# A change to a kernel

A Trainium2 kernel in raw Bass. Each change is traced through the code before it is run; then its result is given, and at the end why.

## The inputs

From the reference program:

~~~python
D_MODEL = 1024
BATCH = 1
SEQ = 256
DEPTH = 2
HEAD_DIM = 128
A_HEADS = D_MODEL // HEAD_DIM
B_HEADS = D_MODEL // HEAD_DIM
HGRN_CHUNK = 64
MOBA_BLOCK = 256
MOBA_TOPK = 3
MOBA_QCHUNK = 16
D_FF = ((8 * D_MODEL // 3 + 255) // 256) * 256
N_EXPERTS = 8
MOE_TOPK = 2
D_FF_EXPERT = 7 * D_MODEL // 2
N_A = DEPTH // 2
N_B = DEPTH - N_A
N_DENSE = (DEPTH + 1) // 2
N_MOE = DEPTH // 2
EPS = 1e-6
kernel_name = "yoco_hgrn2_moba_moe_trunk"
_drawn_inputs = setup_inputs
def setup_inputs(seed: int = 0) -> dict:
    key = jax.random.key(seed)
    ks = jax.random.split(key, 20)
    f32 = jnp.float32
    def dense(k, shape, fan_in):
        return jax.random.normal(k, shape, f32) * (fan_in ** -0.5)
    def gain(k, shape):
        return 1.0 + 0.02 * jax.random.normal(k, shape, f32)
    D = D_MODEL
    return {
        "x": jax.random.normal(ks[0], (BATCH, SEQ, D), f32),
        "attn_norm": gain(ks[1], (DEPTH, D)),
        "ffn_norm": gain(ks[2], (DEPTH, D)),
        "hgrn_w_in": dense(ks[3], (N_A, D, 4 * D), D),
        "hgrn_lb_logits": jax.random.normal(ks[4], (N_A, D), f32),
        "hgrn_out_norm": gain(ks[5], (N_A, D)),
        "hgrn_w_o": dense(ks[6], (N_A, D, D), D),
        "kv_norm": gain(ks[7], (D,)),
        "w_kv": dense(ks[8], (D, 2 * D), D),
        "moba_w_q": dense(ks[9], (N_B, D, D), D),
        "moba_w_o": dense(ks[10], (N_B, D, D), D),
        "ffn_w_gu": dense(ks[11], (N_DENSE, D, 2 * D_FF), D),
        "ffn_w_down": dense(ks[12], (N_DENSE, D_FF, D), D_FF),
        "moe_router": dense(ks[13], (N_MOE, D, N_EXPERTS), D),
        "moe_w_gu": dense(ks[14], (N_MOE, N_EXPERTS, D, 2 * D_FF_EXPERT), D),
        "moe_w_down": dense(ks[15], (N_MOE, N_EXPERTS, D_FF_EXPERT, D), D_FF_EXPERT),
        "final_norm": gain(ks[16], (D,)),
    }
def setup_inputs(seed=0):
    import zlib
    import numpy as np
    out = dict(_drawn_inputs(seed))
    spreads = {}
    factors = {}
    for name, (base, spread) in spreads.items():
        noise = np.random.default_rng([zlib.crc32(name.encode()), seed]).standard_normal(out[name].shape)
        drawn = base * np.exp(spread * noise) if base else spread * noise
        out[name] = __import__('jax').numpy.asarray(drawn.astype(out[name].dtype))
    for name, factor in factors.items():
        out[name] = (out[name] * factor).astype(out[name].dtype)
    return out
~~~

## The kernel

This version passes the check below. Parts that the changes do not touch are left out, as marked.

~~~python
from contextlib import ExitStack
import numpy as np
import concourse.bass as bass
from concourse import mybir
F32 = mybir.dt.float32
F32R = mybir.dt.float32r
I32 = mybir.dt.int32
U32 = mybir.dt.uint32
ACT = mybir.ActivationFunctionType
ALU = mybir.AluOpType
AX_X = mybir.AxisListType.X
P = 128
EPS = 1e-6
RAW_SLOTS = 6
SPLIT_SLOTS = 3
WARM = (10, 10, 4, 8, 8)
PANEL = 2048
def build_trunk(nc, x, attn_norm, ffn_norm, hgrn_w_in, hgrn_lb_logits, hgrn_out_norm, hgrn_w_o,
                kv_norm, w_kv, moba_w_q, moba_w_o, ffn_w_gu, ffn_w_down,
                moe_router, moe_w_gu, moe_w_down, final_norm, out):
    _, S, D = x.shape
    TT = S // P
    KT = D // P
    H = KT
    CH = 64
    NCH = S // CH
    F = ffn_w_down.shape[1]
    E = moe_w_gu.shape[1]
    FE = moe_w_down.shape[2]
    FG = F // 256
    EG = FE // 512
    SCALE = float(P) ** -0.5
    SLOPES = [2.0 ** (-8.0 * (h + 1) / H) for h in range(H)]
    assert hgrn_w_in.shape[0] == 1 and moba_w_q.shape[0] == 1 and S == 256 and H == 8 and TT == 2
    EXTRA = (2 * S - E) // P
    EXTRA = min(EXTRA, 2 * S // (P + 1))
    NPASS = E + EXTRA
    def halves(v):
        k = v.shape[1] // 2
        return [("k", v[:, 0:k, :]), ("k", v[:, k:2 * k, :])]
    def square(w, c0, kh):
        return halves(w[kh * 512:(kh + 1) * 512, c0:c0 + 512].rearrange("(k p) c -> p k c", p=P))
    dense = []
    for c0 in (D, D + 512, 2 * D, 2 * D + 512, 0, 512, 3 * D, 3 * D + 512):
        dense += [square(hgrn_w_in[0], c0, kh) for kh in range(2)]
    AT_WO = len(dense)
    for c0 in (0, 512):
        dense += [square(hgrn_w_o[0], c0, kh) for kh in range(2)]
    AT_FFN = len(dense)
    gu_view = ffn_w_gu[0].rearrange("(k p) (u f) -> p k u f", p=P, u=2)
    down_view = ffn_w_down[0].rearrange("(k p) c -> p k c", p=P)
    ffn_order = [("G", 0)]
    for j in range(1, FG):
        ffn_order += [("G", j), ("D", j - 1)]
    ffn_order += [("D", FG - 1)]
    ffn_panels = []
    for kind, j in ffn_order:
        if kind == "G":
            for kh in range(2):
                dense.append([("u", gu_view[:, 4 * kh:4 * kh + 4, u, j * 256:(j + 1) * 256]) for u in range(2)])
                ffn_panels.append((kind, j, kh))
        else:
            dense.append(halves(down_view[:, 2 * j:2 * j + 2, :]))
            ffn_panels.append((kind, j, 0))
    AT_Q = len(dense)
    for w, c0 in ((moba_w_q[0], 0), (w_kv, 0), (w_kv, D)):
        for c in (c0, c0 + 512):
            dense += [square(w, c, kh) for kh in range(2)]
    AT_KV = AT_Q + 4
    AT_V = AT_KV + 4
    AT_WO2 = len(dense)
    for c0 in (0, 512):
        dense += [square(moba_w_o[0], c0, kh) for kh in range(2)]
    MOE0 = len(dense)
    order = [("G", 0)]
    for j in range(1, EG):
        order += [("G", j), ("D", j - 1)]
    order += [("D", EG - 1)]
    moe_panels = [(k, j, m) for k, j in order for m in range(4 if k == "G" else 2)]
    NP = len(moe_panels)
    ffn_end = {(k, j): n + 1 for n, (k, j, _) in enumerate(ffn_panels)}
    moe_end = {(k, j): n + 1 for n, (k, j, _) in enumerate(moe_panels)}
    assert NP % RAW_SLOTS == 0 and NP % SPLIT_SLOTS == 0
    GR_IN, GR_WO = 0, 8
    GR_FFN = GR_WO + 2
    GR_Q = GR_FFN
    GR_WO2 = GR_Q + 6
    GROUPS = GR_WO2 + 2
    ctx = ExitStack()
    with ctx:
        def sb(name, shape, dt=F32):
            return ctx.enter_context(nc.sbuf_tensor(name, shape, dt))
        def sem(name):
            return ctx.enter_context(nc.semaphore(name))
        w_raw = sb("w_raw", [P, RAW_SLOTS, PANEL])
        w_hi = sb("w_hi", [P, SPLIT_SLOTS, PANEL], F32R)
        w_lo = sb("w_lo", [P, SPLIT_SLOTS, PANEL], F32R)
        h_hi = sb("h_hi", [P, KT, S], F32R)
        h_lo = sb("h_lo", [P, KT, S], F32R)
        a_hi = sb("a_hi", [P, 2, 512], F32R)
        a_lo = sb("a_lo", [P, 2, 512], F32R)
        x_res = sb("x_res", [P, TT, D])
        junk = sb("junk", [P, D])
        gu = junk[:].rearrange("p (n u f s) -> p n u f s", n=2, u=1, s=S)
        work = [sb(f"work{n}", [P, 2048]) for n in (0, 2, 3, 4, 5)]
        with nc.sbuf_tensor("work1", [P, 2048], F32) as work1, nc.sbuf_tensor("work6", [P, 2048], F32) as work6, \
                nc.sbuf_tensor("work7", [P, 2048], F32) as work7:
            work = [work[0], work1] + work[1:] + [work6, work7]
        rounded1, rounded6, rounded7 = (sb(f"rounded{n}", [P, 2048], F32R) for n in (1, 6, 7))
        qT, kT, zT, tT = work[0], work[1], work[2], work[3]
        v_tm, g_tm = work[4], work[5]
        xn = work[6]
        xn_hi, xn_lo = rounded7[:], rounded6[:]
        router_x = work[6]
        early_raw = [work[n][:] for n in (0, 2, 3, 4)]
        moe_gain = work[5][:, D:2 * D]
        final_gain = work[5][:, 0:D]
        y_hi, y_lo = rounded1[:, 0:D], rounded1[:, D:2 * D]
        bias = [work[2 + h // 5][:, 384 * (h % 5):384 * (h % 5) + 384] for h in range(H)]
        q_hi, q_lo = (w[:].rearrange("p (h s) -> p h s", h=H) for w in (rounded6, rounded7))
        probs = [work[5][:, 0:384], work[5][:, 512:896], junk[:, 0:384], junk[:, 512:896]]
        turned_p = [(work[7], work[6])[h // 5][:, 384 * (h % 5):384 * (h % 5) + 384] for h in range(H)]
        ident = sb("ident", [P, P])
        chunk_mask = sb("chunk_mask", [P, P])
        earlier = sb("earlier", [P, P])
        ones = sb("ones", [P, P])
        slot_id = sb("slot_id", [P, P])
        expert_id = sb("expert_id", [P, E])
        alibi = work[0][:, 0:3 * P]
        scan_keep = sb("scan_keep", [P, NCH, CH])
        gain_rows = sb("gain_rows", [6 * KT, P])
        gains = sb("gains", [P, 6 * KT])
        router = sb("router", [P, KT, E])
        sumsq = sb("sumsq", [P, 5, TT])
        mean_sq = sb("mean_sq", [P, 5, TT])
        std = sb("std", [P, 5, TT])
# ... lines 137 to 158 left out
        ps = ctx.enter_context(nc.psum_tensor("ps", [P, 8, 512], F32))
        CONSTS = 7
        GATES_AT = 12
# ... lines 162 to 164 left out
        hi_ready = sem("hi_ready")
        lo_ready = sem("lo_ready")
        panel_used = sem("panel_used")
        x_loaded = [sem("x_loaded0"), sem("x_loaded1")]
# ... lines 169 to 188 left out
        hi_done = sem("hi_done")
        lo_done = sem("lo_done")
        group_free = [sem("group_free0"), sem("group_free1")]
        sig_ready = sem("sig_ready")
# ... lines 193 to 252 left out
        m_gath = sem("m_gath")
        m_ghi = sem("m_ghi")
# ... lines 255 to 258 left out
        def heads(t):
            return t[:].rearrange("p (h s) -> p h s", h=H)
        def tokens(t):
            return t[:].rearrange("p (t d) -> p t d", t=TT)
        def chunks(t):
            return t[:].rearrange("p (n c) -> p n c", c=CH)
        def pair(g):
            return 4 + 2 * (g % 2)
        BEFORE_EARLY = MOE0 + SPLIT_SLOTS - 1 + RAW_SLOTS - 1
        EARLY = [MOE0 + SPLIT_SLOTS + 8 * n for n in range(len(early_raw))]
        def is_early(c, last):
            return last and c in EARLY
        def raw(c, last):
            return early_raw[EARLY.index(c)] if is_early(c, last) else w_raw[:, c % RAW_SLOTS, :]
        def landed(eng, c, passes=0, last=False):
            if is_early(c, last):
                eng.wait_ge(early_landed[EARLY.index(c)], 32)
            else:
                cycles = c // RAW_SLOTS + 1
                if last:
                    cycles -= sum(e < c and (c - e) % RAW_SLOTS == 0 for e in EARLY)
                eng.wait_ge(raw_landed[c % RAW_SLOTS], passes * (32 * (NP // RAW_SLOTS)) + 32 * cycles)
        def split_hi(act, c, passes=0, last=False):
            if last and c >= MOE0 + NP:
                return
            landed(act, c, passes, last)
            if c >= SPLIT_SLOTS:
                act.wait_ge(panel_used, passes * NP + c - SPLIT_SLOTS + 1)
            nc.scalar.activation(w_hi[:, c % SPLIT_SLOTS, :], raw(c, last), ACT.Copy).then_inc(hi_ready, 1)
        def split_lo(dve, c, passes=0, last=False):
            if last and c >= MOE0 + NP:
                return
            dve.wait_ge(hi_ready, passes * NP + c + 1)
            nc.vector.tensor_tensor(w_lo[:, c % SPLIT_SLOTS, :], raw(c, last),
                                    w_hi[:, c % SPLIT_SLOTS, :].bitcast(F32), ALU.subtract).then_inc(lo_ready, 1)
        def moe_gu(e, j, m):
            v = moe_w_gu[0, e].rearrange("(k p) (u f) -> p k u f", p=P, u=2)
            return [("u", v[:, 2 * m:2 * m + 2, u, j * 512:(j + 1) * 512]) for u in range(2)]
        def moe_down(e, j, m):
            v = moe_w_down[0, e].rearrange("(k p) c -> p k c", p=P)
            return halves(v[:, 4 * j + 2 * m:4 * j + 2 * m + 2, :])
        @block.sync
        def _(sp):
            def load(c, src, passes=0, last=False):
# ... lines 303 to 305 left out
                elif c >= RAW_SLOTS:
                    back = RAW_SLOTS
                    while is_early(c - back, last):
                        back += RAW_SLOTS
                    sp.wait_ge(lo_ready, passes * NP + c - back + 1)
                done = early_landed[EARLY.index(c)] if is_early(c, last) else raw_landed[c % RAW_SLOTS]
                for n, (cut, part) in enumerate(src):
# ... lines 313 to 323 left out
            def panel(c, e, passes, last=False):
                kind, j, m = moe_panels[c - MOE0]
                load(c, moe_gu(e, j, m) if kind == "G" else moe_down(e, j, m), passes, last)
            def expert(e, passes, last=False):
                for c in range(MOE0, MOE0 + NP):
                    if not is_early(c, last):
                        panel(c, e, passes, last)
                    if isinstance(passes, int) and c == BEFORE_EARLY:
                        for early in EARLY:
                            panel(early, E - 1, 0, True)
# ... lines 334 to 393 left out
        def _(act):
# ... lines 395 to 399 left out
            def norm_squares(n):
                for t in range(TT):
                    nc.scalar.activation(junk[:], x_res[:, t, :], ACT.Square,
                                         accum_out=sumsq[:, n, t:t + 1]).then_inc(sq_done, 1)
                    act.wait_ge(sq_done, TT * n + t + 1)
            def norm_root(n):
                act.wait_ge(ms_ready, n + 1)
                nc.scalar.activation(std[:, n, :], mean_sq[:, n, :], ACT.Sqrt).then_inc(std_ready, 1)
            def norm_stats(n):
                norm_squares(n)
                norm_root(n)
            def norm_hi(gain, tr, half, hi=h_hi):
                for b in (2 * half, 2 * half + 1):
                    act.wait_ge(tr_done, tr + b + 1)
                    for i in range(2):
                        ins = nc.scalar.activation(hi[:, 2 * b + i, :], ps[:, b, i * S:(i + 1) * S], ACT.Copy,
                                                   scale=gains[:, gain + 2 * b + i:gain + 2 * b + i + 1])
                    ins.then_inc(hi_done, 1)
            def tokens_out(c, g, i, to, norm):
                act.wait_ge(std_ready, norm + 1)
                act.wait_ge(diag_ready, norm + 1)
                act.wait_ge(panel_used, c + 1)
                for t in range(TT):
                    ins = nc.scalar.activation(tokens(to)[:, t, 512 * i:512 * i + 512], ps[:, pair(g) + t, :], ACT.Copy,
                                               scale=rstd[:, norm, t:t + 1])
                ins.then_inc(group_free[g % 2], 1)
# ... lines 426 to 437 left out
            def outputs_hi(b):
                for t in range(TT):
                    act.wait_ge(ot_done, 2 * b + t + 1)
                    for i in range(4):
                        k = 4 * b + i
                        ins = nc.scalar.activation(h_hi[:, k, t * P:(t + 1) * P], ps[:, 4 + 2 * b + t, i * P:(i + 1) * P], ACT.Copy,
                                                   scale=gains[:, GAIN_OUT + k:GAIN_OUT + k + 1])
                    ins.then_inc(ot_hi, 1)
# ... lines 446 to 521 left out
            def probabilities(h):
                act.wait_ge(max_ready, h + 1)
                p = probs[h % 4]
                for t in range(TT):
                    part = p[:, 0:P] if t == 0 else p[:, P:3 * P]
                    ins = nc.scalar.activation(part, part, ACT.Exp, bias=soft[:, h, 2 + t:3 + t], scale=SCALE,
                                               accum_out=soft[:, h, 4 + t:5 + t])
                ins.then_inc(exp_ready, 1)
            def turned_out(h):
                act.wait_ge(pt_done, h + 1)
                nc.scalar.activation(turned_p[h], ps[:, 2 + h % 2, 0:384], ACT.Copy).then_inc(pt_evac, 1)
            for c in range(AT_Q, AT_WO2):
# ... lines 534 to 541 left out
                if c in (AT_Q, AT_Q + 1):
                    act.wait_ge(lo_done, 12)
                    norm_hi(GAIN_KV, 8, c - AT_Q)
                if c in (AT_V + 1, AT_V + 3):
# ... lines 546 to 549 left out
            for h in range(H):
                act.wait_ge(ov_done, h + 1)
                nc.scalar.activation(h_hi[:, h, :], ps[:, 4 + h % 4, 0:S], ACT.Copy).then_inc(ov_hi, 1)
            split_hi(act, AT_WO2 - 1 + SPLIT_SLOTS)
            def router_tokens(half):
                for b in (2 * half, 2 * half + 1):
                    act.wait_ge(tr_done, 12 + b + 1)
                    for i in range(2):
                        k = 2 * b + i
                        ins = nc.scalar.activation(heads(router_x)[:, k, :], ps[:, b, i * S:(i + 1) * S], ACT.Copy,
                                                   scale=gains[:, GAIN_FFN1 + k:GAIN_FFN1 + k + 1])
                    ins.then_inc(hf_ready, 1)
            for c in range(AT_WO2, MOE0):
                if c == MOE0 - 2:
                    router_tokens(0)
                if c == MOE0 - 1:
                    router_tokens(1)
                    norm_root(3)
                split_hi(act, c + SPLIT_SLOTS)
            def gather_hi(passes):
                for b in range(2):
                    act.wait_ge(m_gath, 2 * passes + b + 1)
                    nc.scalar.activation(h_hi[:, 4 * b:4 * b + 4, 0:P],
                                         ps[:, (7, 2)[b], :].rearrange("p (k s) -> p k s", k=4), ACT.Copy).then_inc(m_ghi, 1)
            for t in range(TT):
# ... lines 575 to 578 left out
            def expert(p, last=False):
                def turned_hi(j):
                    act.wait_ge(m_turn, p * EG + j + 1)
                    act.wait_ge(panel_used, p * NP + MOE0 + (moe_end["D", j - 2] if j >= 2 else 0))
                    nc.scalar.activation(a_hi[:, j % 2, :], ps[:, 6, :], ACT.Copy).then_inc(m_ahi, 1)
                def gate(j, c):
                    act.wait_ge(panel_used, p * NP + MOE0 + c + 1)
                    if j >= 2:
                        act.wait_ge(m_turn, p * EG + j - 1)
                    nc.scalar.activation(junk[:, 512 * (j % 2):512 * (j % 2) + 512], ps[:, 2 * (j % 2), :],
                                         ACT.Silu).then_inc(m_silu, 1)
                for c, (kind, j, m) in enumerate(moe_panels):
                    if kind == "D" and j == EG - 2 and m == 0:
                        turned_hi(EG - 1)
                    if kind == "D" and j == EG - 1 and m == 0 and not last:
                        gather_hi(p + 1)
                    if c == NP - 1:
                        act.wait_ge(panel_used, p * NP + MOE0 + NP)
                        nc.scalar.activation(y_hi, ps[:, 4:6, :].rearrange("p b f -> p (b f)"), ACT.Copy).then_inc(m_yhi, 1)
                    if (kind, j, m) == ("G", EG - 1, 3):
                        gate(j, c)
                    split_hi(act, MOE0 + c + SPLIT_SLOTS, p, last)
                    if isinstance(p, int) and c == GATES_AT - 1:
                        act.wait_ge(gap_ready, 1)
                        nc.scalar.activation(route[:, :, 3, 0:1], route[:, :, 2, 0:1], ACT.Exp).then_inc(gate_exp, 1)
                    if kind == "G" and m == 1 and j >= 1:
                        turned_hi(j - 1)
                    if kind == "G" and m == 3:
                        if j < EG - 1:
                            gate(j, c)
                        if j == 2:
                            act.wait_ge(m_selturn, p + 1)
                            nc.scalar.activation(sel_T[:], ps[:, 7, 0:S], ACT.Copy).then_inc(m_selT, 1)
# ... lines 612 to 627 left out
        def _(dve):
            steps = [0]
            def link(ins):
                steps[0] += 1
                ins.then_inc(dve_step, 1)
                dve.wait_ge(dve_step, steps[0])
            def norm_mean(n):
                dve.wait_ge(sq_done, TT * n + TT)
                nc.vector.tensor_scalar(mean_sq[:, n, :], sumsq[:, n, :], 1.0 / D, EPS, ALU.mult, ALU.add).then_inc(ms_ready, 1)
            def norm_scale(n, ms=True):
                if ms:
                    norm_mean(n)
                dve.wait_ge(std_ready, n + 1)
                link(nc.vector.reciprocal(rstd[:, n, :], std[:, n, :]))
            def norm_row(n, bank=0, ms=True):
                norm_scale(n, ms)
                for t in range(TT):
                    ins = nc.vector.tensor_scalar(diag[:, t, :], ident[:], rstd[:, n, t:t + 1], None, ALU.mult)
                ins.then_inc(diag_ready, 1)
                dve.wait_ge(row_done, n + 1)
                nc.vector.tensor_copy(rms_row[:], ps[:, bank, 0:S]).then_inc(row_ready, 1)
                dve.wait_ge(row_ready, n + 1)
            def norm_lo(gain, done, half, hi=h_hi, lo=h_lo):
                for b in (2 * half, 2 * half + 1):
                    dve.wait_ge(hi_done, done + b + 1)
                    for i in range(2):
                        k = 2 * b + i
                        ins = nc.vector.scalar_tensor_tensor(lo[:, k, :], ps[:, b, i * S:(i + 1) * S],
                                                             gains[:, gain + k:gain + k + 1], hi[:, k, :].bitcast(F32),
                                                             ALU.mult, ALU.subtract)
                    ins.then_inc(lo_done, 1)
            def add_group(c, g, i):
                dve.wait_ge(panel_used, c + 1)
                for t in range(TT):
                    xs = x_res[:, t, 512 * i:512 * i + 512]
                    ins = nc.vector.tensor_tensor(xs, xs, ps[:, pair(g) + t, :], ALU.add)
                ins.then_inc(group_free[g % 2], 1)
            def features_out(c, g, i, to):
                dve.wait_ge(panel_used, c + 1)
                for b in range(2):
                    part = heads(to)[:, 4 * i + 2 * b:4 * i + 2 * b + 2, :]
                    ins = nc.vector.tensor_tensor(part, ps[:, pair(g) + b, :].rearrange("p (f s) -> p f s", s=S),
                                                  rms_row[:].unsqueeze(1).broadcast_to([P, 2, S]), ALU.mult)
                    if b == 0:
                        continue
                    ins.then_inc(group_free[g % 2], 1)
# ... lines 674 to 680 left out
            def by_head(a):
                return a.rearrange("p (h v) -> p h v", h=H)
            def carry(n):
                return alpha[:, :, n:n + 1].broadcast_to([P, H, P])
# ... lines 685 to 687 left out
            def keep_causal(t):
                dve.wait_ge(a_done, t + 1)
                for h in range(H):
                    ins = nc.vector.copy_predicated(tokens(tT)[:, t, h * P:(h + 1) * P], chunk_mask[:].bitcast(U32),
                                                    ps[:, 2 * t + h // 4, (h % 4) * P:(h % 4) * P + P])
                ins.then_inc(at_evac, 1)
# ... lines 694 to 754 left out
            def outputs_lo(b):
                for t in range(TT):
                    dve.wait_ge(ot_hi, 2 * b + t + 1)
                    for i in range(4):
                        k = 4 * b + i
                        ins = nc.vector.scalar_tensor_tensor(h_lo[:, k, t * P:(t + 1) * P], ps[:, 4 + 2 * b + t, i * P:(i + 1) * P],
                                                             gains[:, GAIN_OUT + k:GAIN_OUT + k + 1],
                                                             h_hi[:, k, t * P:(t + 1) * P].bitcast(F32), ALU.mult, ALU.subtract)
                    ins.then_inc(ot_lo, 1)
            for b in range(2):
# ... lines 765 to 821 left out
            def biased(h):
                p = probs[h % 4]
                dve.wait_ge(sc_done, h + 1)
                if h >= 4:
                    dve.wait_ge(pt_done, h - 3)
                for t, part in enumerate((slice(0, P), slice(P, 3 * P))):
                    ins = nc.vector.tensor_tensor_reduce(p[:, part], ps[:, h % 2, part], bias[h][:, part], 1.0, -3e38,
                                                         ALU.add, ALU.max, soft[:, h, t:t + 1])
                link(ins)
                nc.vector.tensor_scalar(soft[:, h, 2:4], soft[:, h, 0:2], -SCALE, None, ALU.mult).then_inc(max_ready, 1)
            def normalised(h):
                p = probs[h % 4]
                dve.wait_ge(exp_ready, h + 1)
                link(nc.vector.reciprocal(soft[:, h, 6:8], soft[:, h, 4:6]))
                nc.vector.tensor_scalar(p[:, 0:P], p[:, 0:P], soft[:, h, 6:7], None, ALU.mult)
                nc.vector.tensor_scalar(p[:, P:3 * P], p[:, P:3 * P], soft[:, h, 7:8], None, ALU.mult).then_inc(p_ready, 1)
# ... lines 838 to 852 left out
            for h in range(H):
                dve.wait_ge(ov_hi, h + 1)
                nc.vector.tensor_tensor(h_lo[:, h, :], ps[:, 4 + h % 4, 0:S], h_hi[:, h, :].bitcast(F32),
                                        ALU.subtract).then_inc(ov_lo, 1)
            split_lo(dve, AT_WO2 - 1 + SPLIT_SLOTS)
            for c in range(AT_WO2, MOE0):
                if c < MOE0 - 1:
                    split_lo(dve, c + SPLIT_SLOTS)
                if (c - AT_WO2) % 2 == 1:
# ... lines 862 to 897 left out
            for t in range(TT):
                dve.wait_ge(xn_rounded, t + 1)
                cols = slice(t * D, (t + 1) * D)
                nc.vector.tensor_tensor(xn_lo[:, cols], xn[:, cols], xn_hi[:, cols].bitcast(F32), ALU.subtract).then_inc(xn_split, 1)
            split_lo(dve, MOE0 - 1 + SPLIT_SLOTS)
            def gather_lo(passes):
                for b in range(2):
                    dve.wait_ge(m_ghi, 2 * passes + b + 1)
                    nc.vector.tensor_tensor(h_lo[:, 4 * b:4 * b + 4, 0:P], ps[:, (7, 2)[b], :].rearrange("p (k s) -> p k s", k=4),
                                            h_hi[:, 4 * b:4 * b + 4, 0:P].bitcast(F32), ALU.subtract).then_inc(m_glo, 1)
            gather_lo(0)
            link(nc.vector.tensor_tensor(r[:, :, 2, 1:2], r[:, :, 1, 1:2], r[:, :, 1, 0:1], ALU.subtract))
# ... lines 910 to 942 left out
            def tables_out():
                link(nc.vector.tensor_copy(info_f[:, 0:1], over[:, 1, E - 1:E]))
                nc.vector.tensor_copy(info[:], info_f[:]).then_inc(info_ready, 1)
                dve.wait_ge(info_ready, 1)
            def add_back(p, q, bank=7):
                t, i = q // 2, q % 2
                dve.wait_ge(m_scat, p * 4 + (q - 3))
                xs = x_res[:, t, 512 * i:512 * i + 512]
                nc.vector.scalar_tensor_tensor(xs, ps[:, bank, :], pass_gate[:, t, bass.ds(p, 1)], xs,
                                               ALU.mult, ALU.add).then_inc(m_add, 1)
            def expert(p, last=False):
                def turned_lo(j):
                    dve.wait_ge(m_ahi, p * EG + j + 1)
                    nc.vector.tensor_tensor(a_lo[:, j % 2, :], ps[:, 6, :], a_hi[:, j % 2, :].bitcast(F32),
                                            ALU.subtract).then_inc(m_alo, 1)
                def gated(j):
                    dve.wait_ge(m_silu, p * EG + j + 1)
                    s = junk[:, 512 * (j % 2):512 * (j % 2) + 512]
                    nc.vector.tensor_tensor(s, s, ps[:, 2 * (j % 2) + 1, :], ALU.mult).then_inc(m_act, 1)
                for c, (kind, j, m) in enumerate(moe_panels):
                    if kind == "D" and j == EG - 2 and m == 0:
                        turned_lo(EG - 1)
                    if kind == "D" and j == EG - 1 and m == 0 and not last:
                        gather_lo(p + 1)
                    if (kind, j, m) == ("G", EG - 1, 3):
                        gated(j)
                    if c == NP - 1:
                        dve.wait_ge(m_yhi, p + 1)
                        nc.vector.tensor_tensor(y_lo, ps[:, 4:6, :].rearrange("p b f -> p (b f)"), y_hi.bitcast(F32),
                                                ALU.subtract).then_inc(m_ylo, 1)
                    split_lo(dve, MOE0 + c + SPLIT_SLOTS, p, last)
                    first = isinstance(p, int)
                    if first:
                        k = (c - GATES_AT) // 6 - 1
                        if c == GATES_AT:
                            gate_tables()
                        elif (c - GATES_AT) % 6 == 0 and 0 <= k <= EXTRA:
                            extra_table(k)
                        elif c == GATES_AT + 6 * EXTRA + 8:
                            tables_out()
                    if kind == "G" and m == 1:
                        if j >= 1:
                            turned_lo(j - 1)
                        if j < 2 and not first:
                            add_back(p, 2 * j)
                    if kind == "G" and m == 3:
                        if j < 2 and not first:
                            add_back(p, 2 * j + 1)
                        if j < EG - 1:
                            gated(j)
                        if j == 3 and not last:
                            dve.wait_ge(m_selturn, p + 1)
                            for t in range(TT):
                                ins = nc.vector.tensor_scalar(sel[:, t, :], slot_id[:], pass_rank[:, t, bass.ds(p + 2, 1)], None,
                                                              ALU.is_equal)
                            ins.then_inc(m_sel, 1)
# ... lines 999 to 1011 left out
                nc.vector.tensor_scalar(mean_sq[:, 4, t:t + 1], sumsq[:, 4, t:t + 1], 1.0 / D, EPS, ALU.mult, ALU.add).then_inc(ms_ready, 1)
                dve.wait_ge(std_ready, 5 + t)
                link(nc.vector.reciprocal(rstd[:, 4, t:t + 1], std[:, 4, t:t + 1]))
                for cols in (slice(0, D // 2), slice(D // 2, D)):
                    nc.vector.scalar_tensor_tensor(tokens(xn)[:, t, cols], x_res[:, t, cols], rstd[:, 4, t:t + 1],
                                                   final_gain[:, cols], ALU.mult, ALU.mult).then_inc(out_ready, 1)
        @block.tensor
        def _(pe):
            def product(out_ap, lhs, rhs, start, stop, share=False):
                (lh, ll), (rh, rl) = lhs, rhs
                nc.tensor.matmul(out_ap, lh, rh, start=start, stop=False, skip_group_check=share)
                nc.tensor.matmul(out_ap, lh, rl, start=False, stop=False, skip_group_check=share)
                return nc.tensor.matmul(out_ap, ll, rh, start=False, stop=stop, skip_group_check=share)
            def weights(c, a, n):
                s = c % SPLIT_SLOTS
                return w_hi[:, s, a:a + n], w_lo[:, s, a:a + n]
            def acts(k, t0, n):
                return h_hi[:, k, t0:t0 + n], h_lo[:, k, t0:t0 + n]
            def feature_panel(c, g, kh, middle=None, ops=(h_hi, h_lo), at=1):
                pe.wait_ge(lo_ready, c + 1)
                for k in range(4):
                    for f in range(4):
                        o = ps[:, pair(g) + f // 2, (f % 2) * S:(f % 2) * S + S]
                        ins = product(o, weights(c, k * 512 + f * P, P), tuple(a[:, 4 * kh + k, :] for a in ops),
                                      start=(kh == 0 and k == 0 and f % 2 == 0), stop=(kh == 1 and k == 3), share=True)
                    if k == at and middle:
                        middle()
                ins.then_inc(panel_used, 1)
            def token_panel(c, g, kh, middle=None):
                pe.wait_ge(lo_ready, c + 1)
                for k in range(4):
                    for t in range(TT):
                        ins = product(ps[:, pair(g) + t, :], acts(4 * kh + k, t * P, P), weights(c, k * 512, 512),
                                      start=(kh == 0 and k == 0), stop=(kh == 1 and k == 3))
                    if k == 1 and middle:
                        middle()
                ins.then_inc(panel_used, 1)
            def keep_clock(n, w, x):
                for _ in range(n):
                    nc.tensor.matmul(ps[:, 6, 0:x.shape[1]], w, x, start=True, stop=True)
            def group_begins(g):
                if g >= 2:
                    pe.wait_ge(group_free[g % 2], g // 2)
            def turn_tokens(half):
                for b in (2 * half, 2 * half + 1):
                    for i in range(2):
                        for t in range(TT):
                            k = 2 * b + i
                            ins = nc.tensor.transpose(ps[:, b, i * S + t * P:i * S + (t + 1) * P],
                                                      x_res[:, t, k * P:(k + 1) * P], ident[:])
                    ins.then_inc(tr_done, 1)
            def spread_rms(n, bank=0):
                pe.wait_ge(diag_ready, n + 1)
                for t in range(TT):
                    ins = nc.tensor.matmul(ps[:, bank, t * P:(t + 1) * P], ones[:], diag[:, t, :], start=True, stop=True)
                ins.then_inc(row_done, 1)
            pe.wait_ge(consts, 2)
            keep_clock(WARM[0], ident[:], ident[:])
            pe.wait_ge(x_loaded[0], 16)
            turn_tokens(0)
            pe.wait_ge(attn_gains_loaded, 16)
            nc.tensor.transpose(ps[:, 7, 0:2 * KT], gain_rows[0:2 * KT, :], ident[0:2 * KT, 0:2 * KT]).then_inc(gains_turned, 1)
            pe.wait_ge(x_loaded[1], 16)
            turn_tokens(1)
            keep_clock(WARM[1], ident[:], ident[:])
            pe.wait_ge(gains_ready, 1)
            pe.wait_ge(gains_loaded, 48)
            nc.tensor.transpose(ps[:, 7, 0:6 * KT], gain_rows[:], ident[0:6 * KT, 0:6 * KT]).then_inc(gains_turned, 1)
            def qh(h, a, n):
                return heads(qT)[:, h, a:a + n]
            def kh_(h, a, n):
                return heads(kT)[:, h, a:a + n]
            def vh(t, h, a=0, n=P):
                return tokens(v_tm)[a:a + n, t, h * P:(h + 1) * P]
            def turn_k(t):
                for b in range(2):
                    if t:
                        pe.wait_ge(kt_evac, b + 1)
                    for h in range(4 * b, 4 * b + 4):
                        ins = nc.tensor.transpose(ps[:, b, (h % 4) * P:(h % 4) * P + P], kh_(h, t * P, P), ident[:])
                    ins.then_inc(kt_done, 1)
            def scores(t):
                for h in range(H):
                    ins = nc.tensor.matmul(ps[:, 2 * t + h // 4, (h % 4) * P:(h % 4) * P + P], kh_(h, t * P, P), qh(h, t * P, P),
                                           start=True, stop=True)
                ins.then_inc(a_done, 1)
            def sums(n):
                t, a = n // 2, CH * (n % 2)
                if n:
                    if n == 1:
                        pe.wait_ge(s_ready, 1)
                    else:
                        pe.wait_ge(u_free, n - 1)
                pe.wait_ge(kt_evac, 2 * t + 2)
                for h in range(H):
                    ins = nc.tensor.matmul(ps[:, 2 + h // 4, (h % 4) * P:(h % 4) * P + P],
                                           tokens(zT)[a:a + CH, t, h * P:(h + 1) * P], vh(t, h, a, CH), start=True, stop=True)
                ins.then_inc(u_done, 1)
            def outputs(t):
                pe.wait_ge(at_evac, t + 1)
                pe.wait_ge(s_ready, 1 if t == 0 else 3)
                states = [work[6][:, 0:D], work[6][:, D:2 * D], work[7][:, 0:D]]
                for h in range(H):
                    bank, cols = 2 * t + h // 4, slice((h % 4) * P, (h % 4) * P + P)
                    ins = nc.tensor.matmul(ps[:, bank, cols], tokens(tT)[:, t, h * P:(h + 1) * P], vh(t, h),
                                           start=(h % 4 == 0), stop=True, skip_group_check=True)
                    for half in range(2):
                        n = 2 * t + half
                        if n:
                            ins = nc.tensor.matmul(ps[CH * half:CH * half + CH, bank, cols],
                                                   qh(h, n * CH, CH), states[n - 1][:, h * P:(h + 1) * P],
                                                   start=False, stop=True, skip_group_check=True)
                ins.then_inc(o_done, 1)
            for g in range(8):
                group_begins(g)
                for kh in range(2):
                    c = 2 * g + kh
                    if g == 0:
                        pe.wait_ge(lo_done, 2 * kh + 2)
                    (token_panel if g in (2, 3, 6, 7) else feature_panel)(c, g, kh)
                    if c == 0:
                        pe.wait_ge(lo_done, 4)
                        spread_rms(0)
                    if c == 1:
                        pe.wait_ge(gains_ready, 2)
                        pe.wait_ge(consts, CONSTS)
                    if c == 10:
                        pe.wait_ge(k_ready, 1)
                        pe.wait_ge(row_ready, 1)
                        turn_k(0)
                    if c == 11:
                        pe.wait_ge(group_free[1], 2)
                        sums(0)
                        turn_k(1)
                    if c == 12:
                        sums(1)
                    if c == 13:
                        sums(2)
                        pe.wait_ge(q_ready, 2)
                        pe.wait_ge(kt_evac, 4)
                        scores(0)
                    if c == 14:
                        pe.wait_ge(u_free, 2)
                        scores(1)
                        outputs(0)
                        outputs(1)
            def turn_outputs(b):
                pe.wait_ge(group_free[b], 4)
                for t in range(TT):
                    pe.wait_ge(on_ready, 2 * b + t + 1)
                    for i in range(4):
                        k = 4 * b + i
                        ins = nc.tensor.transpose(ps[:, 4 + 2 * b + t, i * P:(i + 1) * P], tokens(kT)[:, t, k * P:(k + 1) * P], ident[:])
                    ins.then_inc(ot_done, 1)
            def next_half(i):
                pe.wait_ge(group_free[i], (GR_WO + i) // 2 + 1)
                turn_tokens(i)
            turn_outputs(0)
            for i in range(2):
                for kh in range(2):
                    if i == 0:
                        pe.wait_ge(ot_lo, 2 * kh + 2)
                    token_panel(AT_WO + 2 * i + kh, GR_WO + i, kh, (lambda: turn_outputs(1)) if (i, kh) == (0, 0) else None)
                    if i == 1 and kh == 0:
                        next_half(0)
            for n, (kind, j, m) in enumerate(ffn_panels):
                c = AT_FFN + n
                if kind == "G":
                    if m == 0 and j < 2:
                        group_begins(GR_FFN + j)
                    elif m == 0:
                        pe.wait_ge(act_ready, j - 1)
                    if j == 0:
                        pe.wait_ge(lo_done, 4 + 2 * m + 2)
                    pe.wait_ge(lo_ready, c + 1)
                    for k in range(4):
                        for f in range(2):
                            for u in range(2):
                                o = ps[:, pair(GR_FFN + j) + f, u * S:(u + 1) * S]
                                ins = product(o, weights(c, k * 512 + u * 256 + f * P, P), acts(4 * m + k, 0, S),
                                              start=(m == 0 and k == 0 and u == 0), stop=(m == 1 and k == 3), share=True)
                        if (j, m, k) == (0, 0, 1):
                            next_half(1)
                    ins.then_inc(panel_used, 1)
                    if j == 0 and m == 1:
                        spread_rms(1)
                else:
                    pe.wait_ge(alo_ready, j + 1)
                    pe.wait_ge(lo_ready, c + 1)
                    if j == 0:
                        pe.wait_ge(row_ready, 2)
                    for i in range(2):
                        for k in range(2):
                            for t in range(TT):
                                at = k * S + t * P
                                ins = product(ps[:, 2 * i + t, :], (a_hi[:, j % 2, at:at + P], a_lo[:, j % 2, at:at + P]),
                                              weights(c, k * D + i * 512, 512),
                                              start=(j == 0 and k == 0), stop=(j == FG - 1 and k == 1))
                            if j == FG - 1 and (i, k) == (1, 0):
                                pe.wait_ge(x_added, 2)
                                turn_tokens(0)
                        if j == FG - 1 and i == 0:
                            ins.then_inc(down_half, 1)
                    ins.then_inc(panel_used, 1)
            def attn_scores(h):
                if h >= 2:
                    pe.wait_ge(max_ready, h - 1)
                nc.tensor.matmul(ps[:, h % 2, 0:P], qh(h, 0, P), kh_(h, 0, P), start=True, stop=True)
                nc.tensor.matmul(ps[:, h % 2, P:3 * P], qh(h, P, P), kh_(h, 0, S), start=True, stop=True).then_inc(sc_done, 1)
            def turn_p(h):
                pe.wait_ge(p_ready, h + 1)
                if h >= 2:
                    pe.wait_ge(pt_evac, h - 1)
                for at in range(0, 3 * P, P):
                    ins = nc.tensor.transpose(ps[:, 2 + h % 2, at:at + P], probs[h % 4][:, at:at + P], ident[:])
                ins.then_inc(pt_done, 1)
            def second_half():
                pe.wait_ge(x_added, 4)
                turn_tokens(1)
            for g in range(GR_Q, GR_WO2):
                group_begins(g)
                if g == GR_Q + 1:
                    pe.wait_ge(row_ready, 3)
                for kh in range(2):
                    c = AT_Q + 2 * (g - GR_Q) + kh
                    if g in (GR_Q, GR_Q + 2):
                        pe.wait_ge(lo_done, (8 if g == GR_Q else 12) + 2 * kh + 2)
                    if g < GR_Q + 2:
                        middle = {AT_Q: second_half, AT_Q + 1: lambda: spread_rms(2, pair(GR_Q + 1))}.get(c)
                        feature_panel(c, g, kh, middle, (q_hi, q_lo), 1 if c == AT_Q else 2)
                    elif c < AT_V:
                        feature_panel(c, g, kh)
                    else:
                        token_panel(c, g, kh)
                    if c >= AT_V:
                        turn_p(2 * (c - AT_V))
                        turn_p(2 * (c - AT_V) + 1)
                    if AT_V - 2 <= c < AT_WO2 - 2:
                        h = 2 * (c - AT_V) + 4
                        if h == 0:
                            pe.wait_ge(group_free[0], GR_Q // 2 + 2)
                            pe.wait_ge(group_free[1], GR_Q // 2 + 1)
                        if h == 4:
                            pe.wait_ge(group_free[1], GR_Q // 2 + 2)
                        attn_scores(h)
                        attn_scores(h + 1)
            pe.wait_ge(group_free[0], (GR_WO2 + 1) // 2)
            pe.wait_ge(group_free[1], GR_WO2 // 2)
            for h in range(H):
                pe.wait_ge(pt_evac, h + 1)
                if h >= 4:
                    pe.wait_ge(ov_lo, h - 3)
                nc.tensor.matmul(ps[:, 4 + h % 4, 0:S], vh(0, h), turned_p[h][:, 0:S], start=True, stop=False, skip_group_check=True)
                nc.tensor.matmul(ps[:, 4 + h % 4, P:S], vh(1, h), turned_p[h][:, S:3 * P], start=False, stop=True,
                                 skip_group_check=True).then_inc(ov_done, 1)
            def logits(half):
                if half == 0:
                    pe.wait_ge(late_loaded, 32)
                pe.wait_ge(hf_ready, 2 * half + 2)
                for t in range(TT):
                    for k in range(4 * half, 4 * half + 4):
                        ins = nc.tensor.matmul(ps[:, 4 + t, 0:E], heads(router_x)[:, k, t * P:(t + 1) * P], router[:, k, :],
                                               start=(k == 0), stop=(k == KT - 1))
                if half == 1:
                    ins.then_inc(logits_done, 1)
            for i in range(2):
                for kh in range(2):
                    middle = (lambda: logits(0)) if (i, kh) == (1, 1) else None
                    if i == 0:
                        pe.wait_ge(ov_lo, 6 + 2 * kh)
                    token_panel(AT_WO2 + 2 * i + kh, GR_WO2 + i, kh, middle)
                    if i == 1 and kh == 0:
                        pe.wait_ge(group_free[GR_WO2 % 2], GR_WO2 // 2 + 1)
                        turn_tokens(0)
            pe.wait_ge(group_free[(GR_WO2 + 1) % 2], (GR_WO2 + 1) // 2 + 1)
            turn_tokens(1)
            idle = (h_hi[:, 0, 0:P], w_hi[:, MOE0 % SPLIT_SLOTS, 0:512])
            keep_clock(WARM[2], *idle)
            logits(1)
            keep_clock(WARM[3], *idle)
            pe.wait_ge(picked, 1)
            nc.tensor.matmul(ps[:, 5, 0:E], earlier[:], route[:, 0, 7, :], start=True, stop=True)
            nc.tensor.matmul(ps[:, 5, E:2 * E], ones[:], route[:, 0, 7, :], start=True, stop=False)
            nc.tensor.matmul(ps[:, 5, E:2 * E], earlier[:], route[:, 1, 7, :], start=False, stop=True)
            nc.tensor.matmul(ps[:, 5, 2 * E:3 * E], ones[:], route[:, 0, 7, :], start=True, stop=False)
            nc.tensor.matmul(ps[:, 5, 2 * E:3 * E], ones[:], route[:, 1, 7, :], start=False, stop=True).then_inc(ranks_done, 1)
            keep_clock(WARM[4], *idle)
            def gather(passes):
                pe.wait_ge(m_sel, passes + 1)
                for part, xs, ready in ((0, xn_hi, xn_rounded), (1, xn_lo, xn_split)):
                    pe.wait_ge(ready, TT)
                    for b in range(2):
                        for i in range(4):
                            for t in range(TT):
                                at = t * D + (4 * b + i) * P
                                ins = nc.tensor.matmul(ps[:, (7, 2)[b], i * P:(i + 1) * P], xs[:, at:at + P], sel[:, t, :],
                                                       start=(part == 0 and i == 0 and t == 0), stop=(part == 1 and t == TT - 1),
                                                       skip_group_check=True)
                        if part == 1:
                            ins.then_inc(m_gath, 1)
            def scatter(p, q, bank=7):
                t, i = q // 2, q % 2
                if q and bank == 7:
                    pe.wait_ge(m_add, p * 4 + (q - 4))
                for part, y, ready in ((0, y_hi, m_yhi), (1, y_lo, m_ylo)):
                    pe.wait_ge(ready, p)
                    ins = nc.tensor.matmul(ps[:, bank, :], sel_T[:, t * P:(t + 1) * P], y[:, 512 * i:512 * i + 512],
                                           start=(part == 0), stop=(part == 1))
                ins.then_inc(m_scat, 1)
            gather(0)
            def expert(p, last=False):
                def turn(j):
                    pe.wait_ge(m_act, p * EG + j + 1)
                    if j:
                        pe.wait_ge(m_alo, p * EG + j)
                    for i in range(4):
                        ins = nc.tensor.transpose(ps[:, 6, i * P:(i + 1) * P],
                                                  junk[:, 512 * (j % 2) + i * P:512 * (j % 2) + (i + 1) * P], ident[:])
                    ins.then_inc(m_turn, 1)
                pe.wait_ge(m_glo, p * 2 + 2)
                for c, (kind, j, m) in enumerate(moe_panels):
                    first = isinstance(p, int)
                    if kind == "D" and j == EG - 2 and m == 1:
                        turn(EG - 1)
                    if kind == "D" and j == EG - 1 and m == 0 and not last:
                        pe.wait_ge(m_selT, p + 1)
                        gather(p + 1)
                    if kind == "G" and m == 0 and j >= 2:
                        pe.wait_ge(m_act, p * EG + j - 1)
                    if kind == "D" and m == 0:
                        pe.wait_ge(m_alo, p * EG + j + 1)
                        if j == 0 and not first:
                            pe.wait_ge(m_ylo, p)
                    pe.wait_ge(lo_ready, p * NP + MOE0 + c + 1)
                    for k in range(2):
                        if kind == "G":
                            lhs = acts(2 * m + k, 0, P)
                            start, stop = (m == 0 and k == 0), (m == 3 and k == 1)
                        else:
                            i0 = (2 * m + k) * P
                            lhs = (a_hi[:, j % 2, i0:i0 + P], a_lo[:, j % 2, i0:i0 + P])
                            start, stop = (j == 0 and m == 0 and k == 0), (j == EG - 1 and m == 1 and k == 1)
                        for i in range(2):
                            bank = 2 * (j % 2) + i if kind == "G" else 4 + i
                            ins = product(ps[:, bank, :], lhs, weights(MOE0 + c, k * 1024 + i * 512, 512), start=start, stop=stop)
                    ins.then_inc(panel_used, 1)
                    if kind == "G" and m == 1:
                        if j >= 1:
                            turn(j - 1)
                        if j < 2 and not first:
                            scatter(p, 2 * j)
                    if kind == "G" and m == 3:
                        if j < 2 and not first:
                            scatter(p, 2 * j + 1)
                        if j == 2:
                            if first:
                                pe.wait_ge(m_glo, 1)
                            else:
                                pe.wait_ge(m_add, p * 4)
                            for t in range(TT):
                                ins = nc.tensor.transpose(ps[:, 7, t * P:(t + 1) * P], sel_f[:, t, :], ident[:])
                            ins.then_inc(m_selturn, 1)
            expert(0)
            with pe.Fori(1, E - 1) as p:
                expert(p)
            pe.wait_ge(info_ready, 1)
            extra = pe.value_load(info[0:1, 0:1], min_val=0, max_val=EXTRA)
            with pe.If(extra > 0):
                with pe.Fori(0, extra) as i:
                    expert(i + (E - 1))
            expert(extra + (E - 1), last=True)
            pe.wait_ge(m_selT, extra + E)
            for q in range(4):
                scatter(extra + E, q, bank=q)
_INS = ["x", "attn_norm", "ffn_norm", "hgrn_w_in", "hgrn_lb_logits", "hgrn_out_norm", "hgrn_w_o", "kv_norm",
        "w_kv", "moba_w_q", "moba_w_o", "ffn_w_gu", "ffn_w_down", "moe_router", "moe_w_gu", "moe_w_down", "final_norm"]
def kernel(**inputs):
    import concourse.bacc as bacc
    from concourse.bass_utils import run_bass_kernel_spmd
    nc = bacc.Bacc("TRN2", target_bir_lowering=False, num_devices=1)
    arrays, args = {}, []
    for name in _INS:
        a = np.ascontiguousarray(inputs[name])
        arrays[f"in_{name}"] = a
        args.append(nc.dram_tensor(f"in_{name}", a.shape, mybir.dt.from_np(a.dtype), kind="ExternalInput").ap())
    x = inputs["x"]
    args.append(nc.dram_tensor("out_0", x.shape, mybir.dt.from_np(np.dtype(x.dtype)), kind="ExternalOutput").ap())
    build_trunk(nc, *args)
    r = run_bass_kernel_spmd(nc, [arrays], core_ids=[0])
    return r.results[0]["out_0"]
~~~

## The check

Each version is built for the chip and then run in the instruction-level simulator with its race detector on. The run must end, and the outputs must be finite and agree with the reference within bounds. A version can fail by a data race, a semaphore race, a deadlock, NaN or inf, wrong values, a read of memory that it has not written, or a refusal by the build. The simulator fills memory that was never written with NaN and refuses most reads of bytes that still belong to an earlier tile.

## Change 1, to the kernel above

~~~diff
--- before.py
+++ after.py
@@ -13,7 +13,7 @@
 EPS = 1e-6
 RAW_SLOTS = 6
 SPLIT_SLOTS = 3
-WARM = (10, 10, 4, 8, 8)
+WARM = (6, 12, 5, 8, 12, 4)
 PANEL = 2048
 def build_trunk(nc, x, attn_norm, ffn_norm, hgrn_w_in, hgrn_lb_logits, hgrn_out_norm, hgrn_w_o,
                 kv_norm, w_kv, moba_w_q, moba_w_o, ffn_w_gu, ffn_w_down,
@@ -1129,10 +1129,8 @@
                     if g == 0:
                         pe.wait_ge(lo_done, 2 * kh + 2)
                     (token_panel if g in (2, 3, 6, 7) else feature_panel)(c, g, kh)
-                    if c == 0:
-                        pe.wait_ge(lo_done, 4)
+                    if c == 1:
                         spread_rms(0)
-                    if c == 1:
                         pe.wait_ge(gains_ready, 2)
                         pe.wait_ge(consts, CONSTS)
                     if c == 10:
@@ -1285,7 +1283,8 @@
                         turn_tokens(0)
             pe.wait_ge(group_free[(GR_WO2 + 1) % 2], (GR_WO2 + 1) // 2 + 1)
             turn_tokens(1)
-            idle = (h_hi[:, 0, 0:P], w_hi[:, MOE0 % SPLIT_SLOTS, 0:512])
+            pe.wait_ge(lo_ready, MOE0 + 1)
+            idle = (w_hi[:, MOE0 % SPLIT_SLOTS, 512:512 + P], w_hi[:, MOE0 % SPLIT_SLOTS, 0:512])
             keep_clock(WARM[2], *idle)
             logits(1)
             keep_clock(WARM[3], *idle)
@@ -1319,6 +1318,7 @@
                                            start=(part == 0), stop=(part == 1))
                 ins.then_inc(m_scat, 1)
             gather(0)
+            keep_clock(WARM[5], *idle)
             def expert(p, last=False):
                 def turn(j):
                     pe.wait_ge(m_act, p * EG + j + 1)
~~~

### Trace

1. The diff, in order.
 - `WARM` changes from five entries to six: 10,10,4,8,8 becomes 6,12,5,8,12,4. It sets the number of `keep_clock` matmuls into PSUM bank 6.
 - `spread_rms(0)` (bank 0, `diag_ready`, `row_done`) moves from after panel 0 to after panel 1, and `pe.wait_ge(lo_done, 4)` at c == 0 goes.
 - `pe.wait_ge(lo_ready, MOE0 + 1)` is added, and the stationary part of `idle` moves from `h_hi[:, 0, 0:P]` to `w_hi[:, MOE0 % SPLIT_SLOTS, 512:512 + P]`.
 - `keep_clock(WARM[5], *idle)` is added between `gather(0)` and `expert(0)`.

2. WARM. The printed indices are 0 to 5 and the tuple has six entries. The first two calls write `ps[:, 6, 0:128]` with `start=True, stop=True`. Group 1 uses `pair(1)` = 6 and its first product in each bank has start, so a leftover value is not added. Counts of 6 and 12 change only time.

3. Does bank 0 lose its guard in `spread_rms(0)`? `norm_lo` reads banks 0..3 and increments `lo_done` once per bank. For g == 0, kh == 1 the loop runs `pe.wait_ge(lo_done, 2 * kh + 2)`, which is 4, before panel 1. The matmuls follow panel 1, so they start after DVE has read bank 0. The ACT reads are before that too, since `norm_lo` waits `hi_done`. The removed wait is replaced by the one at kh = 1. The next PE writer of bank 0 is `turn_k(0)` at c == 10, after `row_ready` 1, so the copy into `rms_row` is finished.

4. Does the later `row_done` close a cycle? DVE in `norm_row(0)` waits `row_done` 1. PE now gives it only after panel 1, which needs `lo_ready` 2 and `lo_done` 4. The passing order already needed `lo_done` 4. The new need is `split_lo(1)` ahead of `norm_row(0)` on DVE; those calls are in the omitted lines. With three split slots, `split_hi(0..2)` wait on no panel, so a prologue of three is possible without PE. The printed later loops call `split_lo(c + SPLIT_SLOTS)`, meaning slots c..c+2 are split beforehand, which fits. If only panel 3 onward is behind `norm_row`, panels 0 and 1 still run. `features_out` for group 0 waits `panel_used` 2 anyway, which needs nothing from the row. The order itself is not printed, so a small risk stays.

5. The `gains_ready` 2 and `consts` waits still follow `spread_rms(0)`. Their relative order is unchanged, and group 1 writes bank 7 only after them.

6. `idle` first use. Slot MOE0 % 3 is filled by `split_hi(MOE0)`, reached at c = MOE0-3 and gated by `panel_used` MOE0-2. PE has finished all token panels, so that is met. DVE calls `split_lo(MOE0)` at c = MOE0-3; it waits `hi_ready` MOE0+1 and then takes `lo_ready` to MOE0+1. Could DVE be stuck short of it? PE has already passed the `group_free` wait for the add of group 17, which follows panel MOE0-1, and the printed loop places `split_lo(MOE0)` and `split_lo(MOE0+1)` earlier. The wait adds no cycle, and it orders ACT's write through `hi_ready`. `lo_ready` is only incremented by `split_lo`.

7. Legality: the stationary operand is 128 x 128 F32R and the moving one is 128 x 512 F32R, giving 512 fp32, exactly one 2 KiB bank, the limit the Trainium skill's PSUM page gives. Columns 512..639 and 0..511 are inside the 2048-wide slot, fully written by the activation. Values are finite weights.

8. Can the slot be overwritten under the new `keep_clock(4)`? The next writer is `split_hi(MOE0 + 3)`, waiting `panel_used` MOE0+1, given by panel MOE0 in `expert(0)`, later on PE. The skill's TensorE page says matmuls complete in program order, so the idle reads end first. The old stationary, `h_hi[:, 0, 0:P]`, would have met `gather_hi(0)` here: ACT writes it after `m_gath` 1. The new operand avoids this.

9. Is bank 6 free at that point? Its last non-PE reader is `add_group` for group 17 (`pair` = 6), closed by the `group_free[1]` wait. Logits and ranks use banks 4 and 5, gather uses 7 and 2, which ACT and DVE then read while PE writes 6: different banks. `turn(0)` later rewrites bank 6 by PE itself, before `m_turn` lets ACT read it. No accumulation group is open there. Twelve calls for `WARM[4]` come after `ranks_done`, with DVE on bank 5: also disjoint.

10. Weighing. The riskiest new access is the w_hi read after `gather(0)`, closed by `panel_used` MOE0+1 in `split_hi(MOE0 + 3)`. The bank 0 move is closed by the `lo_done` 4 wait at kh = 1. The only open point is the unprinted DVE order around `norm_row(0)`, where a deadlock would need `split_lo(1)` behind it. The forecast is a pass.

Verdict before the run: it passes the check (chance of passing: 91 in 100).

### Result

The version passed the check.

## Why change 1 passed

A near version failed with a data race:

~~~text
RaceCondition: Single-core race (core 0)
WRITE(h_hi) without proper synchronization with prior op READ(h_hi) which is PE instruction #2903, but this WRITE is only synchronized with PE instructions through #2891.
Prior Instruction I-8171 :  PE Matmult out=[dt.float32@ps_set+3072:[[4096, 128], [1, 512]]] in=[dt.float32r@w_hi_set:[[6144, 128], [1, 512]], dt.float32r@h_hi_set:[[2048, 128], [1, 128]]] start_tensor_calc=True stop_tensor_calc=True tile_size=(128, 128) tile_position=(0, 0) 
[cut]
~~~

From that version to this one:

~~~diff
--- before.py
+++ after.py
@@ -14,5 +14,5 @@
 RAW_SLOTS = 6
 SPLIT_SLOTS = 3
-WARM = (6, 12, 4, 8, 8, 4)
+WARM = (6, 12, 5, 8, 12, 4)
 PANEL = 2048
 def build_trunk(nc, x, attn_norm, ffn_norm, hgrn_w_in, hgrn_lb_logits, hgrn_out_norm, hgrn_w_o,
@@ -1284,5 +1284,6 @@
             pe.wait_ge(group_free[(GR_WO2 + 1) % 2], (GR_WO2 + 1) // 2 + 1)
             turn_tokens(1)
-            idle = (h_hi[:, 0, 0:P], w_hi[:, MOE0 % SPLIT_SLOTS, 0:512])
+            pe.wait_ge(lo_ready, MOE0 + 1)
+            idle = (w_hi[:, MOE0 % SPLIT_SLOTS, 512:512 + P], w_hi[:, MOE0 % SPLIT_SLOTS, 0:512])
             keep_clock(WARM[2], *idle)
             logits(1)
~~~

The easiest place to break was `keep_clock(WARM[5], *idle)`, added straight after `gather(0)`. Once `m_gath` reaches 1, ACT's `gather_hi(0)` writes `h_hi[:, 4 * b:4 * b + 4, 0:P]`, and nothing makes ACT wait for clock matmuls issued after that increment.

The near version kept `h_hi[:, 0, 0:P]` as the stationary operand. Its message names a PE matmul at `ps_set+3072`, which is 6 * 512, so bank 6, with `h_hi_set` as an input. The write is synchronized only through #2891. Likely #2891 is the b = 0 increment of `m_gath`: eight matmuls for b = 1 and four clock matmuls then end at #2903. The writer is likely the first copy in `gather_hi(0)`.

Here both operands come from `w_hi` slot `MOE0 % SPLIT_SLOTS`. Its next writer, `split_hi(MOE0 + 3)`, waits for `panel_used` MOE0 + 1, incremented by a later PE matmul, and the Trainium skill's TensorE page has matmuls complete in program order. `pe.wait_ge(lo_ready, MOE0 + 1)` orders the reads after the slot's fill, through `hi_ready`. No run of a version with the new operand but without that wait is shown.

The deciding rule is in the code and the message: a reader issued after an increment is not covered by a wait on it.

On a chip. No chip run of this version is shown, and a pass in the simulator leaves that open.

The trace in hindsight. The forecast was right. Step 8 decided it: it names `split_hi(MOE0 + 3)` and the overwrite by `gather_hi(0)` that the old operand would have met.

Step 4's clause that `panel_used` 2 "needs nothing from the row" holds, and it bears only on the deadlock. `features_out` also multiplies by `rms_row[:]`, a read that the clause does not address; its call for group 0 is in lines left out.

Step 4 rested on the unprinted DVE order around `norm_row(0)`. The pass settles, for the simulator, that `split_lo(1)` is not stuck behind the `row_done` wait. Step 6's claim that `lo_ready` is "only incremented by `split_lo`" holds in the printed lines; parts are left out. Its other counts recompute correctly.

To carry over. When filler matmuls are added after a semaphore increment, check whether any engine released by that increment overwrites their operands, and find the later increment that guards the operand's next writer.
